# Hybrid layer with attention, recurrent and pooling branches and a sixteen-expert mixture

A Trainium2 kernel in Tile, and a series of changes to it. Each change is traced through the code, then its result is given.

The kernel normalises 512 tokens of width 1024, projects them into several branches, merges these into `x1` in SBUF and routes every token to experts. A Python loop over `NE` = 16 expert slots streams weights through the `wb` buffers. The first `NL` = 8 slots use high/low operand pairs and return rows through `YE` and `gather`, while the other eight run in pairs whose rows `back` adds to `x1` by a selection matmul. PSUM pool `ps2` has six slots of tag `b` and two of tag `x0`; semaphores and slot releases are generated from the tile accesses, while in the expert loop and after it, up to `s_man.close()`, `manual_schedule` keeps PE, and at the end VectorE, in the order of the code. Rows beyond an expert's capacity are computed under `tc.If(many > 0)` in a `For_i` loop, after which the final norm is written again.

## The inputs

The reference program's inputs, by name, type and shape:

~~~text
x: float32 [1, 512, 1024]
norm1_g: float32 [1, 1024]
w_in: float32 [1, 1024, 7960]
gm_norm_g: float32 [1, 512]
gm_ws: float32 [1, 4, 128, 128]
gm_b: float32 [1, 4, 128]
conv_w: float32 [1, 4, 512]
conv_b: float32 [1, 512]
lru_wa: float32 [1, 8, 64, 64]
lru_ba: float32 [1, 512]
lru_wx: float32 [1, 8, 64, 64]
lru_bx: float32 [1, 512]
lru_lambda: float32 [1, 512]
cmp_pe: float32 [1, 2, 32, 64]
cmp_w1: float32 [1, 2, 2, 2048, 64]
cmp_w2: float32 [1, 2, 2, 64, 64]
pool_w: float32 [1, 4, 128, 128]
pool_scale: float32 [1, 512]
w_branch: float32 [1, 4, 512, 1024]
w_out: float32 [1, 1024, 1024]
norm2_g: float32 [1, 1024]
router_w_group: float32 [1, 1024, 4]
router_b_group: float32 [1, 4]
router_w_expert: float32 [1, 1024, 16]
router_b_expert: float32 [1, 16]
moe_w_gate: float32 [1, 16, 1024, 512]
moe_w_up: float32 [1, 16, 1024, 512]
moe_w_down: float32 [1, 16, 512, 1024]
final_norm_g: float32 [1024]
~~~

## The kernel

This version passes the check below. Parts that the changes do not touch are left out, as marked.

~~~python
from collections import deque
from contextlib import ExitStack
import concourse.bass as bass
import concourse.tile as tile
from concourse import mybir
from concourse.bass import ds
from concourse._compat import with_exitstack
FT = mybir.dt.float32
FR = mybir.dt.float32r
BF = mybir.dt.bfloat16
I32 = mybir.dt.int32
U32 = mybir.dt.uint32
AF = mybir.ActivationFunctionType
OP = mybir.AluOpType
AX = mybir.AxisListType
PSUM = bass.MemoryType.PSUM
DRAM = bass.MemoryType.DRAM
NEG = -1e30
EPS = 1e-6
EX = dict(uv=3500, lt=3000, xd=0, lru=2000, c1=0, c2=0, mix=0, rb=0, kc=0, v=2000)
FILL = 4400
ORDER = ("kc kc hid ws kvc v c v v v c q q u c u u u xd mix c xd pool mix "
         "mix xd mix pool xd pool rb rb lru rb lru rb lru gb gb pool gb lru gb")
WARM = (30, 6, 6, 2, 0)
class Stream:
    def __init__(self, ahead=2):
        self.todo, self.ready, self.ahead = deque(), deque(), ahead
        self.run, self.heavy, self.credit = None, 0, 0
    def add(self, mm, prep=None, post=None):
        self.todo.append((prep, mm, post))
    def pull(self):
        while self.todo and (self.heavy < self.ahead or not self.todo[0][0]):
            prep, mm, post = self.todo.popleft()
            self.heavy += prep is not None
            self.ready.append((prep() if prep else None, mm, post))
# ... lines 36 to 53 left out
    def fill(self, ns):
        self.credit += ns
        while self.credit > 0:
            c = self.step()
            if not c:
                self.credit = 0
                return
            self.credit -= c
    def until(self, have):
        while not have():
            if not self.step():
                return
    def drain(self):
        while self.step():
            pass
@with_exitstack
def hybrid_layer_kernel(ctx, tc, x, norm1_g, w_in, gm_norm_g, gm_ws, gm_b, conv_w, conv_b, lru_wa,
# ... lines 71 to 75 left out
    V, A, PE, G, S = nc.vector, nc.scalar, nc.tensor, nc.gpsimd, nc.sync
    dbg = dbg or {}
    T, D, KD, NT = 512, 1024, 8, 4
    NE, CAP, FE = 16, 128, 512
    NF, NL, HC = 3, 8, 64
    YS, NONE = NL * CAP, 4096
    C_U, C_V, C_GB, C_RB, C_Q, C_KV, C_XD, C_MG = 0, 512, 1024, 1536, 2048, 2560, 3352, 3864
    MM = 216
    def bcast(ap, n):
        return bass.AP(tensor=ap.tensor, offset=ap.offset, ap=[[0, 128], [1, n]])
    consts = ctx.enter_context(tc.tile_pool(name="consts", bufs=1, side="left"))
    dram = ctx.enter_context(tc.tile_pool(name="dram", bufs=1, space=DRAM))
    HN = dram.tile([T, D], FT, name="HN")
    YE = dram.tile([YS, D], FT, name="YE")
    def const(shape, dtype, name):
        return consts.tile(shape, dtype, name=name)
    raw = ctx.enter_context(tc.tile_pool(name="raw", bufs=3, side="left"))
    hl = ctx.enter_context(tc.tile_pool(name="hl", bufs=3, side="left"))
    small = ctx.enter_context(tc.tile_pool(name="small", bufs=4, side="left"))
    rsm = ctx.enter_context(tc.tile_pool(name="rsm", bufs=2, side="left"))
    s_man = ctx.enter_context(ExitStack())
    s_man.enter_context(tc.manual_schedule(engines={PE.engine}))
    def split(hi, lo, src):
        A.activation(hi, src, AF.Copy)
        return V.tensor_tensor(lo, src, hi.bitcast(FT), op=OP.subtract)
    def mm3(o, w, xx, first, last):
        PE.matmul(o, w[0], xx[0], start=first, stop=False)
        PE.matmul(o, w[0], xx[1], start=False, stop=False)
        PE.matmul(o, w[1], xx[0], start=False, stop=last)
    def pair(shape, pool=None):
# ... lines 106 to 109 left out
        for nm in ("hi", "lo"):
            t = (pool or hl).tile([128, 1024], FR, name=nm)[:, :n]
            r.append(t.rearrange("p (k f) -> p k f", k=shape[1]))
        return r
    def mmb():
        return ps.tile([128, T], FT, name="mm", bufs=3)
    def atb():
        return ps.tile([128, T], FT, name="at", bufs=4)
    nT = ctx.enter_context(tc.tile_pool(name="nT", bufs=1, side="left"))
    nh = nT.tile([128, KD, T], FR, name="nh")
    nl = nT.tile([128, KD, T], FR, name="nl")
    s_y = ExitStack()
    yp = s_y.enter_context(tc.tile_pool(name="yp", bufs=1, side="left"))
    y = {b: yp.tile([128, 4, T], FT, name=f"y{b}") for b in "dbca"}
    s_pc = ExitStack()
    pcp = s_pc.enter_context(tc.tile_pool(name="pcp", bufs=1, side="right"))
    def pconst(shape, dtype, name):
        return pcp.tile(shape, dtype, name=name)
    s_pre = ExitStack()
    pre = s_pre.enter_context(tc.tile_pool(name="pre", bufs=1, side="right"))
    xin = pre.tile([128, NT, D], FT, name="xin")
    xr = x[0].rearrange("(t p) d -> p t d", p=128)
    g1r = pre.tile([KD, 128], FT, name="g1r")
# ... lines 133 to 135 left out
    def load_cols(c0, n, parts=1):
        r = raw.tile([128, 2048], FT, name="raw")[:, :KD * n].rearrange("p (k f) -> p k f", k=KD)
        m = n // parts
        for i in range(0, n, m):
            S.dma_start(r[:, :, i:i + m], w_in[0, :, c0 + i:c0 + i + m].rearrange("(k p) f -> p k f", p=128))
        return r
# ... lines 142 to 164 left out
    def sumsq(dst, src, junk):
        A.activation(junk, src, AF.Square, accum_out=dst)
    def mean_sq(dst, ssq, n):
        V.tensor_scalar(dst, ssq, 1.0 / n, EPS, op0=OP.mult, op1=OP.add)
    def rstd(dst, ssq, n):
        m = small.tile([128, 4], FT, name="ms")
        w = dst.shape[1]
        mean_sq(m[:, :w], ssq, n)
        G.tensor_tensor(dst, m[:, :w], mh[:, :w], op=OP.pow)
# ... lines 174 to 177 left out
    ps0 = s_ps0.enter_context(tc.tile_pool(name="ps0", bufs=1, space=PSUM))
    xt = [ps0.tile([128, T], FT, name=f"xt{k}") for k in range(KD)]
    def warm(n):
        for _ in range(n):
            PE.transpose(xt[-2][:, 384:], ident, ident)
    def norm_s(t):
        junk = pre.tile([128, D], FT, name="junk", bufs=2)
        sumsq(ss1[:, t:t + 1], xin[:, t], junk)
        rstd(rs1[:, t:t + 1], ss1[:, t:t + 1], D)
    def norm_t(t):
        n = D if t + 1 < NT else D // 2
        V.tensor_scalar(xin[:, t, :n], xin[:, t, :n], rs1[:, t:t + 1], None, op0=OP.mult)
        if n < D:
            A.activation(xin[:, t, n:], xin[:, t, n:], AF.Copy, scale=rs1[:, t:t + 1])
        for k in range(KD):
            PE.transpose(xt[k][:, t * 128:(t + 1) * 128], xin[:, t, k * 128:(k + 1) * 128], ident)
    def norm_k(k):
        A.activation(nh[:, k], xt[k], AF.Copy, scale=g1c[:, k:k + 1])
        V.scalar_tensor_tensor(nl[:, k], xt[k], g1c[:, k:k + 1], nh[:, k].bitcast(FT), op0=OP.mult, op1=OP.subtract)
# ... lines 197 to 202 left out
    MZ = pconst([128, T], FT, "MZ")
# ... lines 204 to 211 left out
    def params():
        p = mmb()
        PE.transpose(p[:64, :64], pe_in, ident[:64, :64])
        PE.transpose(p[:, 64:100], prow, ident[:36, :36])
        for g in range(2):
            V.tensor_copy(pe_sb[g * 64:(g + 1) * 64], p[:64, :64].rearrange("p (c l r) -> p c r l", c=2, r=2))
        V.tensor_copy(prm, p[:, 64:100])
# ... lines 219 to 249 left out
    def t2(name="t2", bufs=13):
        return wk.tile([128, T], FT, name=name, bufs=bufs)
    def wtile(pieces):
        hi, lo = pair([128, KD, 128])
        o = 0
        for r, c, w in pieces:
            split(hi[:, :, o:o + w], lo[:, :, o:o + w], r()[:, :, c:c + w])
            o += w
        return hi, lo
    def proj(st, pieces, post, bank):
        def mm(w):
            p = bank()
            for k in range(KD):
                mm3(p, (w[0][:, k], w[1][:, k]), (nh[:, k], nl[:, k]), k == 0, k == KD - 1)
                yield 3 * MM
            return p
        st.add(mm, lambda: wtile(pieces), post)
# ... lines 267 to 291 left out
    def later(c0, n):
        h = []
        def get():
            if not h:
                h.append(load_cols(c0, n))
            return h[0]
        return get
    def have(r):
        return lambda: r
    def q_post(pr):
        def f(p):
            Q[pr] = t2("qT", 4)
            A.activation(Q[pr], p, AF.Copy)
        return f
    Q = {}
# ... lines 307 to 323 left out
    wk = s_p1.enter_context(tc.tile_pool(name="wk", bufs=1, side="right", reuse_waits="tile"))
    psA = ExitStack()
    ps = psA.enter_context(tc.tile_pool(name="ps1", bufs=1, space=PSUM, reuse_waits="tile"))
    vs = wk.tile([128, NT, 256], FT, name="vs")
    ga = wk.tile([128, NT, 24], FT, name="ga")
    w2bd = wk.tile([128, 2, 128], FT, name="w2bd")
    kcbd = wk.tile([128, 2, 64], FT, name="kcbd")
    vcbd = wk.tile([128, 2, 2, 128], FT, name="vcbd")
    hid = wk.tile([128, 2, 32], FT, name="hid")
# ... lines 333 to 363 left out
    def k_split(g, p):
        KH = [wk.tile([128, T], FR, name=f"KH{a}") for a in range(2)]
        KL = [wk.tile([128, T], FR, name=f"KL{a}") for a in range(2)]
# ... lines 367 to 373 left out
    def k1_post(p):
        k1 = t2("k1", 1)
        A.activation(k1, p, AF.Copy)
        KK[1] = k1
    def q_split(pr):
        qs = []
        for h in range(2):
            r_, o_ = slice(h * 64, h * 64 + 64), slice(64 - h * 64, 128 - h * 64)
            q = wk.tile([128, T], FR, name="QS", bufs=2)
# ... lines 383 to 396 left out
    def hid_post(p):
        A.activation(hid[:, :, :31], p[:, :64].rearrange("p (c n) -> p c n", c=2)[:, :, :31], AF.Gelu_apprx_tanh)
    def kvc_mm(_):
        p = mmb()
        PE.matmul(p[:, :31], w2bd[:, 0], hid[:, 0, :31], start=True, stop=True)
        PE.matmul(p[:31, 128:256], hid[:, 1, :31], w2bd[:, 1], start=True, stop=True)
        yield 2 * MM
        return p
    def kvc_post(p):
        for g in range(2):
            gs = slice(g * 64, g * 64 + 64)
            for h in range(2):
                V.tensor_copy(kcbd[h * 64:h * 64 + 64, g, h * 32:h * 32 + 31], p[gs, :31])
            for j in range(4):
                A.activation(vcbd[j * 32:j * 32 + 31, g, j // 2, (j % 2) * 64:(j % 2) * 64 + 64],
                             p[:31, 128 + g * 64:128 + g * 64 + 64], AF.Copy)
    pcTs = {}
    def cmp_jobs(g):
# ... lines 415 to 423 left out
        def post1(p):
            pc = t2().rearrange("p (i h n) -> p i h n", i=NT, h=4)
            mx = wk.tile([128, NT, 4], FT, name="cmx", bufs=2)
            sm = wk.tile([128, NT, 4], FT, name="csm", bufs=2)
# ... lines 428 to 438 left out
        def mm2(_):
            p = mmb()
            for i in range(NT):
                PE.transpose(p[:, i * 128:(i + 1) * 128], h["pc"][:, i].rearrange("p h n -> p (h n)"), ident)
            yield 2 * MM
            return p
        def post2(p):
            pcTs[g] = t2("pcT", 2)
            A.activation(pcTs[g], p, AF.Copy)
            return EX["c2"]
# ... lines 449 to 459 left out
    def w1_prep():
        for c in range(2):
            w1.append(raw.tile([128, 2048], FT, name="raw").rearrange("p (g l e) -> p g l e", g=2, l=16))
            S.dma_start(w1[c], cmp_w1[0, c].rearrange("g (l p) e -> p g l e", p=128))
        return w1
# ... lines 465 to 467 left out
    vss = small.tile([128, 4], FT, name="vss", bufs=1)
    vrs = small.tile([128, 4], FT, name="vrs", bufs=1)
    def proj_v(h):
        o = []
        def prep(q):
            hi, lo = pair([128, 4, 256])
            split(hi, lo, r_v[h]()[:, 4 * q:4 * q + 4])
            return hi, lo
# ... lines 476 to 491 left out
        def post(o):
            for i in range(2):
                d = y["b"][:, 2 * i:2 * i + 2, h * 256:h * 256 + 256]
                A.activation(d, o[i].rearrange("p (t f) -> p t f", t=2), AF.Copy)
            return EX["v"]
# ... lines 497 to 508 left out
    def u_post(g):
        def f(p):
            A.activation(y["a"][:, g], p, AF.Copy)
            if g == 3:
                return uv_gelu()
        return f
    def mix_mm(g):
        def f(_):
            p = mmb()
            for n in range(NT):
                PE.matmul(p[:, n * 128:(n + 1) * 128], vg[n][:, g * 128:(g + 1) * 128], wsT[:, g], start=True,
                          stop=True)
            yield 4 * MM
            return p
        return f
    def mix_post(g):
        def f(p):
            m = t2().rearrange("p (n t) -> p n t", n=NT)
            V.tensor_tensor(m, p.rearrange("p (n t) -> p n t", n=NT), bsb[:, g, None, :].to_broadcast([128, NT, 128]),
                            op=OP.add)
            V.tensor_tensor(y["a"][:, g], m.rearrange("p n t -> p (n t)"), y["a"][:, g], op=OP.mult)
            return EX["mix"]
        return f
    def ws_prep():
        wsr = t2().rearrange("p (g t) -> p g t", g=4)
        S.dma_start(wsr, gm_ws[0].rearrange("g t s -> t g s"))
        S.dma_start(bsb.rearrange("p g t -> p (g t)"), bcast(gm_b[0], 512))
        return wsr
    def ws_mm(wsr):
        V.tensor_tensor(wsr, wsr, lower[:, None, :].to_broadcast([128, 4, 128]), op=OP.mult)
        p = mmb()
        for g in range(4):
            PE.transpose(p[:, g * 128:(g + 1) * 128], wsr[:, g], ident)
        yield 2 * MM
        return p
    def ws_post(p):
        A.activation(wsT.rearrange("p g t -> p (g t)"), p, AF.Copy)
# ... lines 546 to 548 left out
    pw = wk.tile([128, 4, 128], FT, name="pw")
    S.dma_start(pw, pool_w[0].rearrange("g i j -> i g j"))
    wab = wk.tile([128, 2, 4, 128], FT, name="wab")
# ... lines 552 to 555 left out
    PO = {}
    def xd_post(gi):
        def f(p):
            w = 2 << gi
            X = t2()
# ... lines 561 to 569 left out
            f_ = small.tile([128, 16], FT, name="pf")
# ... lines 571 to 575 left out
    def pool_mm(gi):
        def f(_):
            p = mmb()
            PE.matmul(p, pw[:, gi], PO[gi], start=True, stop=True)
            yield 4 * MM
            return p
        return f
    def pool_post(gi):
        return lambda p: A.activation(y["d"][:, gi], p, AF.Copy, scale=psc[:, gi:gi + 1])
    XC, TH, BB = {}, {}, {}
# ... lines 586 to 596 left out
    def gb_post(c):
        def f(p):
            ge = t2()
            A.activation(ge, p, AF.Gelu_apprx_tanh)
            GE[c] = ge
            if scanned:
                gate(c)
        return f
    GE, scanned = {}, []
    def gate(c):
        V.tensor_tensor(y["b"][:, c], BB[c][2], GE[c], op=OP.mult)
# ... lines 608 to 669 left out
    def att_s(n):
        g, u, i, a = units[n]
        N = 128 * (i + 1)
        KH, KL = KK[g]
# ... lines 674 to 680 left out
    def att_max(n):
        g, u, i, a = units[n]
        N = 128 * (i + 1)
        d = U[n]
        mx = small.tile([128, 2], FT, name="mx", bufs=4)
        d["sm"] = small.tile([128, 2], FT, name="sm", bufs=4)
# ... lines 687 to 695 left out
    def att_norm(n):
        g, u, i, a = units[n]
        N = 128 * (i + 1)
# ... lines 699 to 704 left out
    def att_t(n):
        g, u, i, a = units[n]
        N = 128 * (i + 1)
# ... lines 708 to 718 left out
    def att_v(n):
# ... lines 720 to 722 left out
        if (i, a) == (0, 0):
            accs[pr] = ps.tile([128, T], FT, name="acc", bufs=1)
# ... lines 725 to 735 left out
    NU = len(units)
# ... lines 737 to 762 left out
    ps = ctx.enter_context(tc.tile_pool(name="ps2", bufs=1, space=PSUM, reuse_waits="tile"))
    def bank(tag="b", bufs=6):
        return ps.tile([128, T], FT, name=tag, bufs=bufs)
    rt = ctx.enter_context(tc.tile_pool(name="rt", bufs=1, side="right", reuse_waits="tile"))
    hl2 = ctx.enter_context(tc.tile_pool(name="hl2", bufs=1, side="right", reuse_waits="tile"))
    wbx = ctx.enter_context(tc.tile_pool(name="wbx", bufs=1, side="right", reuse_waits="tile"))
    xmp = ctx.enter_context(tc.tile_pool(name="xmp", bufs=1, side="right", reuse_waits="tile"))
    xm = xmp.tile([128, NT * D], FT, name="xm")
    macc = xm.rearrange("p (k t) -> p k t", k=KD)
    x1 = xm.rearrange("p (t d) -> p t d", t=NT)
    mgp = ctx.enter_context(tc.tile_pool(name="mgp", bufs=1, side="right", reuse_waits="tile"))
    mhl = [mgp.tile([128, 2, KD, 128], FR, name=f"m{t}") for t in range(NT)]
    s_ac = ExitStack()
    acp = s_ac.enter_context(tc.tile_pool(name="acp", bufs=1, side="right", reuse_waits="tile"))
    s_wl = ExitStack()
    wo = []
    def wo_load(hf, q):
        r = raw.tile([128, 2048], FT, name="raw").rearrange("p (k f) -> p k f", k=4)
        S.dma_start(r, w_out[0, q * 512:q * 512 + 512, hf * 512:hf * 512 + 512].rearrange("(k p) f -> p k f", p=128))
        for k in range(0, 4, 2):
            d = slice(4 * q + k, 4 * q + k + 2)
            split(wo[hf][0][:, d], wo[hf][1][:, d], r[:, k:k + 2])
    order = "dbca"
    for bi, b in enumerate(order):
        br = "abcd".index(b)
        yh = acp.tile([128, 4, T], FR, name="yh", bufs=1)
        yl = acp.tile([128, 4, T], FR, name="yl", bufs=1)
# ... lines 790 to 793 left out
        if bi == 3:
            s_y.close()
            wlp = s_wl.enter_context(tc.tile_pool(name="wlp", bufs=1, side="left", reuse_waits="tile"))
            wo.append([wlp.tile([128, KD, 512], FR, name=n) for n in ("woh", "wol")])
            wo.append([nh, nl])
        for dblk in range(2):
            r_wb = (wbx.tile([128, 2048], FT, name="wbx") if bi + dblk else raw.tile([128, 2048], FT, name="raw"))
# ... lines 801 to 803 left out
            for d2 in range(2):
# ... lines 805 to 809 left out
                for d1 in range(2):
# ... lines 811 to 815 left out
                    tg = acp.tile([128, T], FT, name="tg", bufs=2)
# ... lines 817 to 826 left out
                    if not bi + dt_:
                        V.memset(acp.tile([128, 64], FT, name="gap"), 0.0)
# ... lines 829 to 836 left out
    wop = s_wo.enter_context(tc.tile_pool(name="wop", bufs=1, side="right", reuse_waits="tile"))
    for q in range(2):
        wo_load(1, q)
    wb = [[raw.tile([128, 2048], FT, name="raw")] for _ in range(3)] + [[wbx.tile([128, 2048], FT, name="wbx")]]
    def hl_pair(pool):
        return [pool.tile([128, 1024], FT, name=n) for n in ("hi", "lo")]
# ... lines 843 to 847 left out
    g2b = wop.tile([128, D], FT, name="g2b")
    G.dma_start(g2b, bcast(norm2_g[0], D))
    fgc = rt.tile([128, KD], FT, name="fgc")
    g2c = wop.tile([128, KD], FT, name="g2c")
    wr = wop.tile([128, KD, 24], FT, name="wr")
    br_ = wop.tile([128, 24], FT, name="br")
# ... lines 854 to 863 left out
    e16_i = wop.tile([128, 16], I32, name="e16_i")
    G.iota(e16_i, pattern=[[1, 16]], base=0, channel_multiplier=0)
    e16 = wop.tile([128, 16], FT, name="e16")
    V.tensor_copy(e16, e16_i)
    g16_i = wop.tile([128, 4, 4], I32, name="g16_i")
    G.iota(g16_i, pattern=[[1, 4], [0, 4]], base=0, channel_multiplier=0)
    g16 = wop.tile([128, 16], FT, name="g16")
    V.tensor_copy(g16, g16_i.rearrange("p a b -> p (a b)"))
    du_i = wop.tile([128, NT, 2], I32, name="du_i")
    G.iota(du_i, pattern=[[128, NT], [0, 2]], base=1, channel_multiplier=1)
    idx = rt.tile([128, NT, 2], I32, name="idx")
    ow = rt.tile([128, NT, 2, NE], FT, name="ow")
    pcs, ovs = [rt.tile([128, NT, 2], FT, name=n) for n in ("pcs", "ovs")]
    lz = rt.tile([128, 2, NT, 2], FT, name="lz")
    efs, rows = lz[:, 0], lz[:, 1]
    V.tensor_copy(rows, du_i)
    V.memset(rsm.tile([128, 32], FT, name="gap"), 0.0)
    cnt = rt.tile([128, 16], I32, name="cnt")
    cmax = rt.tile([128, 1], I32, name="cmax")
    ws = rt.tile([128, NE], FT, name="ws")
    Msel = [rt.tile([128, 16], BF, name=f"Msel{t}") for t in range(NT)]
    ss2 = wop.tile([128, NT, 2], FT, name="ss2")
    rs2 = rt.tile([128, NT], FT, name="rs2")
    nw = [0]
    def wload(ap, h):
        ws = wb[nw[0] % len(wb)]
        nw[0] += 1
        n, m = 2048 // len(ws), ap.shape[0] // 256 // len(ws)
        src = ap.rearrange("(k p) f -> p k f", p=128)
        for i, w in enumerate(ws):
            k = (h * len(ws) + i) * m
            S.dma_start(w.rearrange("p (k f) -> p k f", k=m), src[:, k:k + m])
        return [w[:, j:j + 1024] for w in ws for j in range(0, n, 1024)]
# ... lines 897 to 906 left out
    order += [(moe_w_down, s, h) for h in range(2) for s in (NE - 1, NE - 2)]
    assert len(order) == 6 * NE
    ready, loaded, used = deque(), deque(), [0, set()]
    wreg = {}
    def load(n):
        while nw[0] < min(n, len(order)):
            w, s, h = order[nw[0]]
            i = 2 * nw[0]
            if s >= NF and s not in wreg:
                wreg[s] = S.value_load(cnt[0:1, s:s + 1], min_val=NF, max_val=NE - 1)
            a = w[0, s] if s < NF else w[0, ds(wreg[s], 1)].rearrange("o k f -> (o k) f")
            loaded.extend((i + j, s < NL, v) for j, v in enumerate(wload(a, h)))
    def done(i):
        used[1].add(i)
        while used[0] in used[1]:
            used[0] += 1
        load(len(wb) + used[0] // 2)
    def feed(ahead=2):
        while loaded and len(ready) < ahead:
            i, big, w = loaded.popleft()
            ready.append((i, gsplit(w) if big else w))
            if big:
                done(i)
# ... lines 930 to 932 left out
    def wo_mm(t, hf):
        p = bank()
        for k in range(KD):
            mm3(p, (mhl[t][:, 0, k], mhl[t][:, 1, k]), (wo[hf][0][:, k], wo[hf][1][:, k]), k == 0, k == KD - 1)
            yield
        xs = x1[:, t, hf * 512:hf * 512 + 512]
        V.scalar_tensor_tensor(xs, p, 0.5, xs, op0=OP.mult, op1=OP.add)
        jk = wop.tile([128, 512], FT, name="jk2", bufs=2)
        sumsq(ss2[:, t, hf:hf + 1], xs, jk)
    XS, MS = {}, {}
    def r_t(t, q):
        p = bank()
        for k in range(4):
            c = (q * 4 + k) * 128
            PE.transpose(p[:, k * 128:(k + 1) * 128], x1[:, t, c:c + 128], ident)
        dst = xTb[t % 2][:, q * 4:q * 4 + 4].rearrange("p k t -> p (k t)")
        A.activation(dst, p, AF.Copy)
    def sm(n, w):
        return rsm.tile([128, w], FT, name=n)
    def r_mm(t):
        p = bank()
        for k in range(KD):
            PE.matmul(p[:, :24], xTb[t % 2][:, k], wr[:, k], start=k == 0, stop=k == KD - 1)
        return p
    def r_rs(t):
        s2 = sm("s2", 1)
        V.tensor_tensor(s2, ss2[:, t, 0:1], ss2[:, t, 1:2], op=OP.add)
        rstd(rs2[:, t:t + 1], s2, D)
    def r_top(t, p):
# ... lines 962 to 966 left out
        gi8 = rsm.tile([128, 8], U32, name="gi8")
# ... lines 968 to 975 left out
        ei8 = rsm.tile([128, 8], U32, name="ei8")
# ... lines 977 to 980 left out
        OH = rsm.tile([128, 2, 16], FT, name="OH")
# ... lines 982 to 987 left out
    def r_h2(t, behind=None):
        h2 = h2b[t]
        with tc.issue_after(behind) if behind else ExitStack():
            V.scalar_tensor_tensor(h2, x1[:, t], rs2[:, t:t + 1], g2b, op0=OP.mult, op1=OP.mult)
        G.dma_start(HN[t * 128:t * 128 + 128], h2)
        HH2[t] = h2
    HH2, SEL, PP = {}, {}, {}
    def r_pos(t):
        OH, ef, lg, g8, e8, o0 = XS[t]
        p = PP[t] = bank()
        for tt in range(t):
            PE.matmul(p[:, :16], ones, Msel[tt], start=tt == 0, stop=False)
        PE.matmul(p[:, :16], upper, Msel[t], start=t == 0, stop=True)
        sel = wop.tile([128, 128], FT, name="sel", bufs=4)
        V.tensor_scalar(sel, slot, p[:, 0:1], o0, op0=OP.is_equal, op1=OP.mult)
        SEL[t] = sel
    def r_idx(t):
# ... lines 1005 to 1012 left out
        V.tensor_scalar(ng, g8[:, 0:1], -1.0, None, op0=OP.mult)
        A.activation(e4, lg[:, :4], AF.Exp, bias=ng, accum_out=gs)
        V.tensor_tensor(wd, e8[:, 1:2], e8[:, 0:1], op=OP.subtract)
        A.activation(ed, wd, AF.Exp)
# ... lines 1017 to 1020 left out
        V.tensor_tensor(ow[:, t], OH, w_[:, :, None].to_broadcast([128, 2, 16]), op=OP.mult)
    x0 = [bank("x0", 2), bank("x0", 2)]
    def disp(t, ks=range(KD)):
        sel, h2 = SEL[t], HH2[t]
        for k in ks:
            PE.matmul(x0[k // 4][:, (k % 4) * 128:(k % 4 + 1) * 128], h2[:, k * 128:(k + 1) * 128], sel, start=t == 0 and k % 4 == 0, stop=t == NT - 1,
                      skip_group_check=True)
    def run(g, n=99):
        for _ in range(n):
            if next(g, 0) == 0:
                return
# ... lines 1032 to 1034 left out
    wbp = ctx.enter_context(tc.tile_pool(name="wbp", bufs=1, side="left", reuse_waits="tile"))
    wb += [[wbp.tile([128, 2048], FT, name=f"wb{i}")] for i in range(4)]
    load(len(wb))
    pend = []
    for t in range(NT):
# ... lines 1040 to 1045 left out
        wb.append([mgp.tile([128, 2048], FT, name=f"m{t}")])
# ... lines 1047 to 1050 left out
        pend = [lambda t=t: r_t(t, 0), no, lambda t=t: (r_t(t, 1), r_rs(t)), no,
                lambda t=t: (r_top(t, r_mm(t)), r_h2(t, MS[t])), no, no,
                ] + ([lambda t=t: (r_pos(t - 1), r_idx(t - 1))] if t else [])
    r_t(3, 0)
    disp(0, range(4))
# ... lines 1056 to 1065 left out
    for t in (2, 3):
        with tc.issue_after(MS[3]):
            r_idx(t)
    pcnt = bank()
    for t in range(NT):
        PE.matmul(pcnt[:, :16], ones, Msel[t], start=t == 0, stop=t == NT - 1)
    s_wo.close()
    ep = ctx.enter_context(tc.tile_pool(name="ep", bufs=2, side="right", reuse_waits="tile"))
    def x_tile(i, n, dt=FR):
        return ep.tile([128, KD, 128], dt, name=f"X{n}{i}", bufs=1)
    def h_tile(n, dt=FR):
        return ep.tile([128, 4, 128], dt, name=f"H{n}", bufs=1)
    XQ = [[x_tile(i, n) for n in "HL"] for i in range(2)]
    HQ = [h_tile(n) for n in "HL"]
    Ht = [ep.tile([128, FE], FT, name=f"H{i}", bufs=1) for i in range(2)]
    ng, after = [0], []
    def gsplit(w):
        k = 2 * (ng[0] % 4)
        ng[0] += 1
        hi, lo = nh[:, k:k + 2], nl[:, k:k + 2]
        with tc.issue_after(after[0]) if after else ExitStack():
            split(hi.rearrange("p k f -> p (k f)"), lo.rearrange("p k f -> p (k f)"), w)
        return hi, lo
    def xsplit(q, p):
        XH, XL = q
        for i in range(2):
            s = split(XH[:, i * 4:i * 4 + 4].rearrange("p k t -> p (k t)"),
                      XL[:, i * 4:i * 4 + 4].rearrange("p k t -> p (k t)"), p[i])
        return s
    def xt(X, q):
        ps_ = []
        for i in range(2):
            p = bank()
            for k in range(4):
                c = (i * 4 + k) * 128
                PE.transpose(p[:, k * 128:(k + 1) * 128], X[:, c:c + 128], ident)
            ps_.append(p)
        xsplit(q, ps_)
        return q
    def up_mm(p, q, g, j):
        for k in range(2):
            mm3(p, (q[0][:, 2 * j + k], q[1][:, 2 * j + k]), (g[0][:, k], g[1][:, k]), j + k == 0, j == 3 and k == 1)
    def h_tr(H):
        p = bank()
        for k in range(4):
            PE.transpose(p[:, k * 128:(k + 1) * 128], H[:, k * 128:(k + 1) * 128], ident)
        HH, HL = HQ
        split(HH.rearrange("p k t -> p (k t)"), HL.rearrange("p k t -> p (k t)"), p)
        return HH, HL
    def dn_mm(po, hq, g, j):
        for hf in range(2):
            mm3(po[hf], (hq[0][:, j], hq[1][:, j]), (g[0][:, hf], g[1][:, hf]), j == 0, j == 3)
    def take():
        i, g = ready.popleft()
        feed()
        return g
    def raw_piece():
        feed()
        r = ready.popleft()
        feed()
        return r
    Yt = hl_pair(hl)
    Xt = hl_pair(hl) + hl_pair(hl2)
    Yt.append(Xt.pop())
    KEYS, CB, xl = [], {}, {}
    tw = Ht[1][:, :256].rearrange("p (i e) -> p i e", e=32)
    def x_load(s):
        i = s - 1 if s < NL else NL - 1 + (s - NL) // 2
        at = CB["id"][:, 0, s:s + 1] if s < NL else CB["id"][:, 1, (s - NL) // 2:(s - NL) // 2 + 1]
        G.indirect_dma_start(out=Xt[i % 3], out_offset=None, in_=HN, in_offset=bass.IndirectOffsetOnAxis(ap=at, axis=0),
                             bounds_check=T - 1, oob_is_err=False)
        return Xt[i % 3]
    def places():
# ... lines 1139 to 1142 left out
        for k, d, n in ((key, cnt[:, NF:NL], NL - NF), (nk, cnt[:, NL:], NE - NL)):
            v8 = sm("g8", 8)
            i8 = rsm.tile([128, 8], U32, name="gi8")
            V.max(v8, k[:, NF:])
            V.max_index(i8, v8, k[:, NF:])
            V.tensor_scalar(d, i8[:, :n], float(NF), None, op0=OP.add)
            v.append(v8)
        KEYS.extend((key, nk, *v))
    def row_table():
        r = tw[:, :, 16:]
        V.tensor_tensor(r, slot[:, None, :16].to_broadcast([128, 8, 16]),
                        efs.rearrange("p t c -> p (t c)")[:, :, None].to_broadcast([128, 8, 16]), op=OP.is_equal)
        V.tensor_tensor(r, r, rows.rearrange("p t c -> p (t c)")[:, :, None].to_broadcast([128, 8, 16]), op=OP.mult)
        V.tensor_copy(tw[:, :, :16], ow.rearrange("p t c e -> p (t c) e"))
    def place_rows(p):
        key, nk, v1, v2 = KEYS
        wp, wd = sm("pen", 16), sm("e8", 8)
        fl = rsm.tile([128, 2, 16], FT, name="OH")
        it = CB["id"] = rsm.tile([128, 2, 16], I32, name="OH")
        V.tensor_scalar(it[:, 0, 1:NF], p[:, 17:16 + NF], -1.0, 0.0, op0=OP.add, op1=OP.max)
        for s in range(1, NF):
            xl[s] = x_load(s)
        V.tensor_copy(ws, p[:, :NE])
        V.tensor_copy(fl[:, 0], p[:, 16:32])
        V.tensor_copy(wp[:, :NF], ws[:, :NF])
        for k, v, o, n in ((key, v1, NF, NL - NF), (nk, v2, NL, NE - NL)):
            f, g = [Ht[1][:, c:c + 16 * n].rearrange("p (a b) -> p a b", b=16) for c in (256, 384)]
            V.tensor_tensor(f, k[:, None, :].to_broadcast([128, n, 16]), v[:, :n, None].to_broadcast([128, n, 16]),
# ... lines 1171 to 1179 left out
        for h in range(2):
            r, c = slice(h * HC, h * HC + HC), slice(NL + 1 - h, NE, 2)
            V.tensor_copy(it[r, 1, :4], it[:HC, 0, c])
            V.tensor_copy(wd[r, :4], wp[:HC, c])
        CB[0], CB[1] = wp, wd
    def token_rows():
        key = KEYS[0]
        blk, cap = sm("po", 16), sm("po", 16)
        n = NE - NF
        f = Ht[0][:, 256:256 + n * n].rearrange("p (a b) -> p a b", b=n)
        V.tensor_tensor(f, key[:, None, NF:].to_broadcast([128, n, n]), key[:, NF:, None].to_broadcast([128, n, n]),
# ... lines 1191 to 1219 left out
    def nextx(e):
        n = e + 1
        if n < NL:
            q[n] = xt(xl[n], XQ[n % 2])
        else:
            d = x_tile(0, "HL"[(n - NL) // 2 % 2], FT)
            for a in range(2):
                p = bank()
                for k in range(4):
                    c = (a * 4 + k) * 128
                    PE.transpose(p[:, k * 128:(k + 1) * 128], xl[n][:, c:c + 128], ident)
                o = d[:, a * 4:a * 4 + 4].rearrange("p k t -> p (k t)")
                (A.activation(o, p, AF.Copy) if a else V.tensor_copy(o, p))
            for h in range(2):
                q[n + 1 - h] = d[:, :, h * HC:h * HC + HC]
        m = n + XA - 1 if n < NL else n + 2 * (XA - 1)
        if m >= NL > n:
            m = NL + 2 * (m - NL)
        if m < NE:
            xl[m] = x_load(m)
    feed()
    q = {0: XQ[0]}
    after.append(xsplit(q[0], x0).ins)
    with tc.issue_after(after[0]):
        places()
        row_table()
    A.activation(small.tile([128, 1], FT, name="sil"), q[0][0][:, 4, :1].bitcast(FT), AF.Silu)
    XA = 3
# ... lines 1248 to 1251 left out
    after.clear()
    pgu, H, hq, Y, YQ = {}, {}, {}, {}, []
    def run_up(k, e, js):
        if js[0] == 0:
            pgu[k] = bank()
        for j in js:
            up_mm(pgu[k], q[e], take(), j)
        if js[-1] == 3 and k == "U":
            V.tensor_tensor(H[e], H[e], pgu[k], op=OP.mult)
        elif js[-1] == 3:
            H[e] = Ht[e % 2]
            A.activation(H[e], pgu[k], AF.Silu)
    def h_half(e, s):
        p = bank()
        for c in range(2):
            PE.transpose(p[:, c * 128:(c + 1) * 128], H[e][:, s * 256 + c * 128:s * 256 + c * 128 + 128], ident)
        o = [v[:, 2 * s:2 * s + 2].rearrange("p k t -> p (k t)") for v in HQ]
        split(o[0], o[1], p[:, :256])
    def up_halves(e):
        g, p, n = [], [bank(), bank()], [0, 0]
        for s, j in ((0, 0), (0, 1), (1, 0), (0, 2), (0, 3), (1, 1), (1, 2), (1, 3)):
            if j == len(g):
                feed(1)
                g.append(ready.popleft()[1])
            up_mm(p[s][:, :256], q[e], [v[:, :, s * 256:s * 256 + 256] for v in g[j]], j)
            n[s] += 1
# ... lines 1278 to 1284 left out
    def run_dn(e, mid=None):
        po = [bank("x0", 2) for _ in range(2)]
        for j in range(4):
            dn_mm(po, hq[e], take(), j)
            if mid and not j:
                mid()
        Y[e] = Yt[e % 3]
        for hf in range(2):
            A.activation(Y[e][:, hf * 512:hf * 512 + 512], po[hf], AF.Copy, scale=(CB[0] if e else ws)[:, e:e + 1])
        G.dma_start(YE[e * CAP:e * CAP + CAP], Y[e])
    def s_up(k, e, js):
        if js[0] == 0:
            pgu[k] = bank()
        p = pgu[k]
        for j in js:
            i, w = raw_piece()
            for k2 in range(2):
                for h in range(2):
                    PE.matmul(p[h * HC:h * HC + HC, :256], q[e][:, 2 * j + k2],
                              w[:, k2 * 512 + h * 256:k2 * 512 + h * 256 + 256], start=j + k2 == 0,
                              stop=j == 3 and k2 == 1, skip_group_check=True)
            done(i)
        if js[-1] == 3 and k == "U":
            V.tensor_tensor(H[e], H[e], p[:, :256], op=OP.mult)
        elif js[-1] == 3:
            H[e] = Ht[e % 2][:, :256]
            A.activation(H[e], p[:, :256], AF.Silu)
    def s_tr(e):
        p = bank()
        for c in range(2):
            PE.transpose(p[:, c * 128:c * 128 + 128], H[e][:, c * 128:c * 128 + 128], ident)
        d = h_tile("HL"[e % 2], FT)[:, :2]
        A.activation(d.rearrange("p k t -> p (k t)"), p[:, :256], AF.Copy)
        hq[e] = [d[:, j % 2, j // 2 * HC:j // 2 * HC + HC] for j in range(4)]
    def pair_dn(i):
        po = [bank("x0", 2) for _ in range(2)]
        feed(8)
        r = [ready.popleft() for _ in range(8)]
        for j in range(4):
            v = [r[j // 2 * 4 + 2 * h + j % 2] for h in range(2)]
            for hf in range(2):
                for h in range(2):
                    PE.matmul(po[hf][h * HC:h * HC + HC], hq[NL + 2 * i + 1 - h][j],
                              v[h][1][:, hf * 512:hf * 512 + 512], start=j == 0, stop=j == 3, skip_group_check=True)
            for k, _ in v:
                done(k)
        YQ[:] = [x_tile(1, n).rearrange("p k f -> p (k f)") for n in "HL"]
        w = CB[1][:, i:i + 1]
        for hf in range(2):
            c = slice(hf * 512, hf * 512 + 512)
            A.activation(YQ[0][:, c], po[hf], AF.Copy, scale=w)
            V.scalar_tensor_tensor(YQ[1][:, c], po[hf], w, YQ[0][:, c].bitcast(FT), op0=OP.mult, op1=OP.subtract)
    PT, WT = [], []
    def pair_sel(i):
        if not i:
            PT.append(Yt[0].rearrange("p (a t s) -> p a t s", a=2, t=NT))
            WT.append(hl2.tile([128, 1024], FR, name="lo").rearrange("p (a t) -> p a t", a=2))
        d, w, r = PT[0][:, i % 2], WT[0][:, i % 2], sm("g8", 8).rearrange("p (t c) -> p t c", c=2)
        V.tensor_scalar(r, rows, -128.0 * (3 - i), None, op0=OP.add)
        for t in range(NT):
            V.tensor_scalar(d[:, t], slot, r[:, t, 0:1], None, op0=OP.is_equal)
            V.scalar_tensor_tensor(d[:, t], slot, r[:, t, 1:2], d[:, t], op0=OP.is_equal, op1=OP.add)
        p = bank()
        for t in range(NT):
            PE.transpose(p[:, t * 128:(t + 1) * 128], d[:, t], ident)
        A.activation(w, p, AF.Copy)
        return w
    def back(w, t):
        for hf in range(2):
            p = bank()
            c = slice(hf * 512, hf * 512 + 512)
            for j in range(2):
                PE.matmul(p, w[:, t * 128:(t + 1) * 128], YQ[j][:, c], start=j == 0, stop=j == 1)
            V.tensor_tensor(x1[:, t, c], x1[:, t, c], p, op=OP.add)
    def gather():
        for c in range(2):
            for t in range(NT):
                G.indirect_dma_start(out=x1[:, t], out_offset=None, in_=YE, compute_op=OP.add,
                                     in_offset=bass.IndirectOffsetOnAxis(ap=idx[:, t, c:c + 1], axis=0),
                                     bounds_check=YS - 1, oob_is_err=False)
    for e in range(NE):
        up, i = run_up if e < NL else s_up, (e - NL) // 2
        up("G", e, range(4) if e < 2 else range(2))
        if e == 0:
            p = bank()
            for k in range(2 * NT):
                PE.matmul(p[:, :32], ph[:, k], tw[:, k], start=k == 0, stop=k == 2 * NT - 1)
# ... lines 1372 to 1376 left out
        if e > 1:
            if e <= NL:
                hq[e - 1] = h_tr(H[e - 1])
            else:
                s_tr(e - 1)
            up("G", e, range(2, 4))
        if e < NL or (e - NL) % 2 and e + 1 < NE:
            nextx(e)
        if e == NL - 1:
# ... lines 1386 to 1388 left out
        if e == NL:
            gather()
        if e > NL and (e - NL) % 2 == 0:
            pair_dn(i - 1)
        up("U", e, range(4))
        if e >= NL and (e - NL) % 2:
            wsel = pair_sel(i)
        elif e > NL:
            for t in range(NT):
                back(wsel, t)
    s_tr(NE - 1)
    old = [w[0] for w in (wb[i % len(wb)] for i in range(len(order), len(order) + len(wb))) if len(w) == 1]
    fgb = old[0][:, :D]
    def final_g():
        for h in range(2):
            p = bank()
            for k in range(4):
                PE.matmul(p[:, k * 128:k * 128 + 128], fgc[:, 4 * h + k, None].to_broadcast([128, 128]), ident,
                          start=True, stop=True)
            A.activation(fgb[:, h * 512:h * 512 + 512], p, AF.Copy)
    pair_dn(3)
    FN = {}
    fin = [w[:, h * D:h * D + D] for w in old[1:4] for h in range(2)]
    def norm_s(t):
        s3 = small.tile([128, 2], FT, name="s3")
        for h in range(2):
            c = slice(h * 512, h * 512 + 512)
            A.activation(fin[4 + t % 2][:, c], x1[:, t, c], AF.Square, scale=1.0 / 32, accum_out=s3[:, h:h + 1])
        FN[t] = s3
    def norm_r(t):
        s3, r3 = FN[t], small.tile([128, 1], FT, name="r3")
        V.tensor_scalar(r3, s3[:, 0:1], EPS, s3[:, 1:2], op0=OP.add, op1=OP.add)
        A.activation(r3, r3, AF.Sqrt)
        V.reciprocal(r3, r3)
        FN[t] = r3
    def put(t):
        o = fin[t]
        for h in range(2):
            c = slice(h * 512, h * 512 + 512)
            V.scalar_tensor_tensor(o[:, c], x1[:, t, c], FN[t], fgb[:, c], op0=OP.mult, op1=OP.mult)
            S.dma_start(out[0, t * 128:(t + 1) * 128, c], o[:, c])
    s_man.enter_context(tc.manual_schedule(engines={V.engine}))
    final_g()
    sq = small.tile([128, 1], FT, name="sq")
    A.activation(sq, fgb[:, :1], AF.Square)
    A.activation(sq, sq, AF.Sqrt)
    for t in range(NT):
        back(wsel, t)
        norm_s(t)
        if t:
            norm_r(t - 1)
        if t > 1:
            put(t - 2)
    put(2)
    norm_r(3)
    put(3)
    s_man.close()
    many = nc.values_load(cmax[0:1, 0:1], min_val=0, max_val=16 * T)
    with tc.If(many > 0):
        V.tensor_tensor(ow, ow, ovs[:, :, :, None].to_broadcast([128, NT, 2, NE]), op=OP.mult)
        Xf = hl_pair(hl)
        XQ = [[x_tile(i, n) for n in "HL"] for i in range(2)]
        HQ[:] = [h_tile(n) for n in "HL"]
        with tc.For_i(0, NE, 1) as e:
            ws = [[wload(w[0, ds(e, 1)].rearrange("o k f -> (o k) f"), h) for h in range(2)]
                  for w in (moe_w_gate, moe_w_up, moe_w_down)]
            for c, t in [(c, t) for c in range(2) for t in range(NT)]:
                X = Xf[t % 2]
                S.dma_start(X, HN[t * 128:t * 128 + 128])
                q_ = xt(X, XQ[t % 2])
                gu = [bank() for _ in range(2)]
                for i in range(2):
                    for j in range(4):
                        up_mm(gu[i], q_, gsplit(ws[i][j // 2][j % 2]), j)
                H_ = Ht[t % 2]
                A.activation(H_, gu[0], AF.Silu)
                V.tensor_tensor(H_, H_, gu[1], op=OP.mult)
                hq_ = h_tr(H_)
                po = [bank("x0", 2) for _ in range(2)]
                for j in range(4):
                    dn_mm(po, hq_, gsplit(ws[2][j // 2][j % 2]), j)
                for hf in range(2):
                    xs = x1[:, t, hf * 512:hf * 512 + 512]
                    V.scalar_tensor_tensor(xs, po[hf], ow[:, t, c, ds(e, 1)], xs, op0=OP.mult, op1=OP.add)
        S.dma_start(fgb, bcast(final_norm_g, D))
        for t in range(NT):
            norm_s(t)
            norm_r(t)
            put(t)
_INS = ['x', 'norm1_g', 'w_in', 'gm_norm_g', 'gm_ws', 'gm_b', 'conv_w', 'conv_b', 'lru_wa', 'lru_ba', 'lru_wx',
# ... lines 1479 to 1481 left out
_OUTS = [((1, 512, 1024), 'float32')]
def kernel(**inputs):
# ... lines 1484 to 1487 left out
    from concourse.bass_utils import run_bass_kernel_spmd as _run
    nc = _bacc.Bacc("TRN2", target_bir_lowering=False, num_devices=1)
    arrays, args = {}, []
    for name in _INS:
        a = _np.ascontiguousarray(inputs[name])
        arrays[f"in_{name}_dram"] = a
        args.append(nc.dram_tensor(f"in_{name}_dram", a.shape, _mybir.dt.from_np(a.dtype), kind="ExternalInput").ap())
    for i, (shape, dtype) in enumerate(_OUTS):
        dt = _mybir.dt.from_np(_np.dtype(dtype))
        args.append(nc.dram_tensor(f"out_{i}_dram", shape, dt, kind="ExternalOutput").ap())
# ... lines 1498 to 1503 left out
~~~

## The check

Each version is built for the chip and then run in the instruction-level simulator with its race detector on. The run must end, and the outputs must be finite and agree with the reference within bounds. A version can fail by a data race (a PSUM bank conflict among them), a semaphore race, a deadlock, NaN or inf, wrong values, a read of memory that it has not written, or a refusal by the build. The simulator fills memory that was never written with NaN and refuses most reads of bytes that still belong to an earlier tile. Tile gives a tile its slot at its first write; tiles of one tag take their slots in the order in which the code first writes them, while other ready work may be reordered; a deadlock over slots is found when the kernel is built.

## Change 1, to the kernel above

This one passes the check and is taken as given; later changes start from it.

~~~diff
--- before.py
+++ after.py
@@ -1334,6 +1334,18 @@
             c = slice(hf * 512, hf * 512 + 512)
             A.activation(YQ[0][:, c], po[hf], AF.Copy, scale=w)
             V.scalar_tensor_tensor(YQ[1][:, c], po[hf], w, YQ[0][:, c].bitcast(FT), op0=OP.mult, op1=OP.subtract)
+    XB, XP = [], {}
+    def x1_split():
+        XB.append(WT[0][:, 0, :128])
+        A.activation(XB[0], ident, AF.Copy)
+        XB.extend(v.rearrange("p (t a) f -> p t (a f)", t=NT) for v in (nh, nl))
+        for t in range(NT):
+            split(XB[1][:, t], XB[2][:, t], x1[:, t])
+    def x1_mm(t):
+        XP[t] = [bank() if t + 1 < NT else bank("x0", 2) for _ in range(2)]
+        for hf, p in enumerate(XP[t]):
+            for v in XB[1:]:
+                PE.matmul(p, XB[0], v[:, t, hf * 512:hf * 512 + 512], start=v is XB[1], stop=False)
     PT, WT = [], []
     def pair_sel(i):
         if not i:
@@ -1351,11 +1363,12 @@
         return w
     def back(w, t):
         for hf in range(2):
-            p = bank()
+            p = XP[t][hf] if t in XP else bank()
             c = slice(hf * 512, hf * 512 + 512)
             for j in range(2):
-                PE.matmul(p, w[:, t * 128:(t + 1) * 128], YQ[j][:, c], start=j == 0, stop=j == 1)
-            V.tensor_tensor(x1[:, t, c], x1[:, t, c], p, op=OP.add)
+                PE.matmul(p, w[:, t * 128:(t + 1) * 128], YQ[j][:, c], start=t not in XP and j == 0, stop=j == 1)
+            if t not in XP:
+                V.tensor_tensor(x1[:, t, c], x1[:, t, c], p, op=OP.add)
     def gather():
         for c in range(2):
             for t in range(NT):
@@ -1413,7 +1426,7 @@
         s3 = small.tile([128, 2], FT, name="s3")
         for h in range(2):
             c = slice(h * 512, h * 512 + 512)
-            A.activation(fin[4 + t % 2][:, c], x1[:, t, c], AF.Square, scale=1.0 / 32, accum_out=s3[:, h:h + 1])
+            A.activation(fin[4 + t % 2][:, c], XP[t][h] if XP else x1[:, t, c], AF.Square, scale=1.0 / 32, accum_out=s3[:, h:h + 1])
         FN[t] = s3
     def norm_r(t):
         s3, r3 = FN[t], small.tile([128, 1], FT, name="r3")
@@ -1425,7 +1438,7 @@
         o = fin[t]
         for h in range(2):
             c = slice(h * 512, h * 512 + 512)
-            V.scalar_tensor_tensor(o[:, c], x1[:, t, c], FN[t], fgb[:, c], op0=OP.mult, op1=OP.mult)
+            V.scalar_tensor_tensor(o[:, c], XP[t][h] if XP else x1[:, t, c], FN[t], fgb[:, c], op0=OP.mult, op1=OP.mult)
             S.dma_start(out[0, t * 128:(t + 1) * 128, c], o[:, c])
     s_man.enter_context(tc.manual_schedule(engines={V.engine}))
     final_g()
~~~

## Change 2, on top of change 1

~~~diff
--- before.py
+++ after.py
@@ -1409,6 +1409,8 @@
         elif e > NL:
             for t in range(NT):
                 back(wsel, t)
+        if e == NE - 2:
+            x1_split()
     s_tr(NE - 1)
     old = [w[0] for w in (wb[i % len(wb)] for i in range(len(order), len(order) + len(wb))) if len(w) == 1]
     fgb = old[0][:, :D]
@@ -1419,6 +1421,9 @@
                 PE.matmul(p[:, k * 128:k * 128 + 128], fgc[:, 4 * h + k, None].to_broadcast([128, 128]), ident,
                           start=True, stop=True)
             A.activation(fgb[:, h * 512:h * 512 + 512], p, AF.Copy)
+    final_g()
+    for t in range(NT - 1):
+        x1_mm(t)
     pair_dn(3)
     FN = {}
     fin = [w[:, h * D:h * D + D] for w in old[1:4] for h in range(2)]
@@ -1438,7 +1443,7 @@
         o = fin[t]
         for h in range(2):
             c = slice(h * 512, h * 512 + 512)
-            V.scalar_tensor_tensor(o[:, c], XP[t][h] if XP else x1[:, t, c], FN[t], fgb[:, c], op0=OP.mult, op1=OP.mult)
+            V.scalar_tensor_tensor(o[:, c], x1[:, t, c], FN[t], fgb[:, c], op0=OP.mult, op1=OP.mult)
             S.dma_start(out[0, t * 128:(t + 1) * 128, c], o[:, c])
     s_man.enter_context(tc.manual_schedule(engines={V.engine}))
     final_g()
@@ -1446,6 +1451,8 @@
     A.activation(sq, fgb[:, :1], AF.Square)
     A.activation(sq, sq, AF.Sqrt)
     for t in range(NT):
+        if t + 1 == NT:
+            x1_mm(t)
         back(wsel, t)
         norm_s(t)
         if t:
@@ -1457,10 +1464,13 @@
     put(3)
     s_man.close()
     many = nc.values_load(cmax[0:1, 0:1], min_val=0, max_val=16 * T)
+    XP.clear()
     with tc.If(many > 0):
+        for t in range(NT):
+            back(wsel, t)
         V.tensor_tensor(ow, ow, ovs[:, :, :, None].to_broadcast([128, NT, 2, NE]), op=OP.mult)
         Xf = hl_pair(hl)
-        XQ = [[x_tile(i, n) for n in "HL"] for i in range(2)]
+        XQ = [[x_tile(0, n) for n in "HL"]] * 2
         HQ[:] = [h_tile(n) for n in "HL"]
         with tc.For_i(0, NE, 1) as e:
             ws = [[wload(w[0, ds(e, 1)].rearrange("o k f -> (o k) f"), h) for h in range(2)]
~~~

The change seeds PSUM with `x1` before the last `back`, calls `final_g` early as well, points `put` at `x1`, and adds `back` and a shared `XQ` pair under `tc.If`. Two things are to be checked: whether `x1` holds the last pair's rows when `put` reads it, and whether the later `final_g` can get `bank()` slots while `XP` holds its tiles.

The four entries of `XP` are filled by `x1_mm`: `t` = 0, 1, 2 before `pair_dn(3)`, and `t` = 3 inside the final loop. In each `back(wsel, t)` of that loop `t` is therefore in `XP`, and `if t not in XP:` skips the `V.tensor_tensor` into `x1`. `put` reads `x1[:, t, c]`, which lacks the last pair's rows. That is a fault of values, and it would show only in a kernel that can be built.

Tag `b` has 6 slots. The three early `x1_mm` calls take two each, so 6 are held, and each pair stays live until the `A.activation` of `norm_s(t)` has read it. The later `final_g()` opens a new `bank()` tile before the loop and finds 0 free. A slot returns only after `norm_s(t)`, which needs the matmuls of `back(wsel, t)`. PE is under `tc.manual_schedule(engines={PE.engine})` until `s_man.close()`, so those matmuls stand behind the matmuls of `final_g`, which wait for the slot. The circle is closed, and the build meets it before any value is computed.

Verdict: it deadlocks.

Result: the version deadlocked.

~~~text
DeadlockException: Deadlock detected!
Tile b_7489 (needed by I-7490, InstMatmult from kernel.py::1421) is waiting for a slot of tag 'b' (without tag= or offset=, a tile's tag is its name) of pool 'ps2' (bufs=6); all of that tag's slots are held by b_7445, b_7446, b_7451, b_7452, b_7457, b_7458.
If the tiles on a line above must be live at the same time, raise bufs= for their tag or give some of them another tag.
  line 1521, in kernel: with _tile.TileContext(nc) as tc:
~~~

## Change 3, on top of change 1

~~~diff
--- before.py
+++ after.py
@@ -1409,6 +1409,8 @@
         elif e > NL:
             for t in range(NT):
                 back(wsel, t)
+        if e == NE - 2:
+            x1_split()
     s_tr(NE - 1)
     old = [w[0] for w in (wb[i % len(wb)] for i in range(len(order), len(order) + len(wb))) if len(w) == 1]
     fgb = old[0][:, :D]
@@ -1419,6 +1421,9 @@
                 PE.matmul(p[:, k * 128:k * 128 + 128], fgc[:, 4 * h + k, None].to_broadcast([128, 128]), ident,
                           start=True, stop=True)
             A.activation(fgb[:, h * 512:h * 512 + 512], p, AF.Copy)
+    final_g()
+    for t in range(NT - 1):
+        x1_mm(t)
     pair_dn(3)
     FN = {}
     fin = [w[:, h * D:h * D + D] for w in old[1:4] for h in range(2)]
@@ -1441,11 +1446,12 @@
             V.scalar_tensor_tensor(o[:, c], XP[t][h] if XP else x1[:, t, c], FN[t], fgb[:, c], op0=OP.mult, op1=OP.mult)
             S.dma_start(out[0, t * 128:(t + 1) * 128, c], o[:, c])
     s_man.enter_context(tc.manual_schedule(engines={V.engine}))
-    final_g()
     sq = small.tile([128, 1], FT, name="sq")
     A.activation(sq, fgb[:, :1], AF.Square)
     A.activation(sq, sq, AF.Sqrt)
     for t in range(NT):
+        if t + 1 == NT:
+            x1_mm(t)
         back(wsel, t)
         norm_s(t)
         if t:
@@ -1457,7 +1463,10 @@
     put(3)
     s_man.close()
     many = nc.values_load(cmax[0:1, 0:1], min_val=0, max_val=16 * T)
+    XP.clear()
     with tc.If(many > 0):
+        for t in range(NT):
+            back(wsel, t)
         V.tensor_tensor(ow, ow, ovs[:, :, :, None].to_broadcast([128, NT, 2, NE]), op=OP.mult)
         Xf = hl_pair(hl)
         XQ = [[x_tile(i, n) for n in "HL"] for i in range(2)]
~~~

The change accumulates the last `back` onto `x1` in PSUM, moves `final_g` ahead of `pair_dn(3)`, clears `XP` before `tc.If`, and under it repeats `back` into `x1`. Two things are to be checked: whether `XQ`'s `x_tile(1)` tiles can take `YQ`'s slots after `back` reads them under `tc.If`, and whether every `bank()` tile gets a slot while `XP` holds six.

`pair_dn(3)` binds `YQ` to `x_tile(1, n)` tiles, tags `XH1` and `XL1`, and `x_tile` gives each tag `bufs=1`. The repeated `back(wsel, t)` under `tc.If` reads them as `YQ[j][:, c]`. In the same block `XQ = [[x_tile(i, n) for n in "HL"] for i in range(2)]` asks at `i` = 1 for a second tile of each tag, first written by `xsplit` inside `For_i`.

A slot returns after all accessors of its tile, and an If block is scheduled as one unit. `YQ[0]` was written outside the block and is read in it, so its slot returns when the whole block is done. The block is done only after its loop, the loop needs an `XH1` slot, and the single slot is held: 1 of 1. The circle is closed.

The banks hold. The early `final_g` takes two `b` slots before the three early `x1_mm` calls take six; `pair_dn(3)` and the last `x1_mm` use `x0`. `put` reads `XP` for the last time ahead of the block, and `XP.clear()` keeps the block from reading it. The `XH1` circle is enough to stop the build.

Verdict: it deadlocks.

Result: the version deadlocked.

~~~text
DeadlockException: Deadlock detected!
Tile XH1_7612 (needed by I-7616, BassTileLoopBlock from kernel.py::1474) is waiting for a slot of tag 'XH1' (without tag= or offset=, a tile's tag is its name) of pool 'ep' (bufs=1); all of that tag's slots are held by XH1_7481.
If the tiles on a line above must be live at the same time, raise bufs= for their tag or give some of them another tag.
  line 1520, in kernel: with _tile.TileContext(nc) as tc:
~~~

## Change 4, on top of change 1

~~~diff
--- before.py
+++ after.py
@@ -1409,6 +1409,8 @@
         elif e > NL:
             for t in range(NT):
                 back(wsel, t)
+        if e == NE - 2:
+            x1_split()
     s_tr(NE - 1)
     old = [w[0] for w in (wb[i % len(wb)] for i in range(len(order), len(order) + len(wb))) if len(w) == 1]
     fgb = old[0][:, :D]
@@ -1419,6 +1421,9 @@
                 PE.matmul(p[:, k * 128:k * 128 + 128], fgc[:, 4 * h + k, None].to_broadcast([128, 128]), ident,
                           start=True, stop=True)
             A.activation(fgb[:, h * 512:h * 512 + 512], p, AF.Copy)
+    final_g()
+    for t in range(NT - 1):
+        x1_mm(t)
     pair_dn(3)
     FN = {}
     fin = [w[:, h * D:h * D + D] for w in old[1:4] for h in range(2)]
@@ -1441,11 +1446,12 @@
             V.scalar_tensor_tensor(o[:, c], XP[t][h] if XP else x1[:, t, c], FN[t], fgb[:, c], op0=OP.mult, op1=OP.mult)
             S.dma_start(out[0, t * 128:(t + 1) * 128, c], o[:, c])
     s_man.enter_context(tc.manual_schedule(engines={V.engine}))
-    final_g()
     sq = small.tile([128, 1], FT, name="sq")
     A.activation(sq, fgb[:, :1], AF.Square)
     A.activation(sq, sq, AF.Sqrt)
     for t in range(NT):
+        if t + 1 == NT:
+            x1_mm(t)
         back(wsel, t)
         norm_s(t)
         if t:
~~~

The change accumulates the last `back` onto `x1` in PSUM through `XP` and moves `final_g` ahead of `pair_dn(3)`, leaving the `tc.If` body as it was. Two things are to be checked: whether `norm_s` and `put` under `tc.If` read a sum that includes what `For_i` adds to `x1`, and whether `bank()` inside `For_i` can get slots given the last readers of `XP`.

No line empties `XP`, which has four keys after the final loop. Under `tc.If` the expression `XP[t][h] if XP else x1[:, t, c]` therefore selects PSUM again in both `norm_s` and `put`. `XP[t]` holds the split copy of `x1` plus the last pair, whereas `For_i` adds into `xs`, a view of `x1`. With `many > 0` the output would lack the loop's additions. That is a fault of values, and it needs a kernel that runs.

Tag `b` has 6 slots, and `XP[0]`, `XP[1]` and `XP[2]` hold two each. Their last readers are now the `norm_s` and `put` calls under `tc.If`, which stand after `For_i`. Inside the loop `xt` opens with `p = bank()` and finds 0 free. An If block is scheduled as one unit, so tiles written outside it and read in it return their slots when the block is done. The block needs its loop, the loop needs a `b` slot, and all 6 wait for the block. The circle is closed when the kernel is built, so it is met before any wrong value.

Verdict: it deadlocks.

Result: the version deadlocked.

~~~text
DeadlockException: Deadlock detected!
Tile b_7603 (needed by I-7584, BassTileLoopBlock from kernel.py::1471) is waiting for a slot of tag 'b' (without tag= or offset=, a tile's tag is its name) of pool 'ps2' (bufs=6); all of that tag's slots are held by b_7445, b_7446, b_7451, b_7452, b_7457, b_7458.
If the tiles on a line above must be live at the same time, raise bufs= for their tag or give some of them another tag.
  line 1517, in kernel: with _tile.TileContext(nc) as tc:
~~~

## Change 5, on top of change 1

~~~diff
--- before.py
+++ after.py
@@ -1409,6 +1409,8 @@
         elif e > NL:
             for t in range(NT):
                 back(wsel, t)
+        if e == NE - 2:
+            x1_split()
     s_tr(NE - 1)
     old = [w[0] for w in (wb[i % len(wb)] for i in range(len(order), len(order) + len(wb))) if len(w) == 1]
     fgb = old[0][:, :D]
@@ -1419,6 +1421,9 @@
                 PE.matmul(p[:, k * 128:k * 128 + 128], fgc[:, 4 * h + k, None].to_broadcast([128, 128]), ident,
                           start=True, stop=True)
             A.activation(fgb[:, h * 512:h * 512 + 512], p, AF.Copy)
+    final_g()
+    for t in range(NT - 1):
+        x1_mm(t)
     pair_dn(3)
     FN = {}
     fin = [w[:, h * D:h * D + D] for w in old[1:4] for h in range(2)]
@@ -1441,11 +1446,12 @@
             V.scalar_tensor_tensor(o[:, c], XP[t][h] if XP else x1[:, t, c], FN[t], fgb[:, c], op0=OP.mult, op1=OP.mult)
             S.dma_start(out[0, t * 128:(t + 1) * 128, c], o[:, c])
     s_man.enter_context(tc.manual_schedule(engines={V.engine}))
-    final_g()
     sq = small.tile([128, 1], FT, name="sq")
     A.activation(sq, fgb[:, :1], AF.Square)
     A.activation(sq, sq, AF.Sqrt)
     for t in range(NT):
+        if t + 1 == NT:
+            x1_mm(t)
         back(wsel, t)
         norm_s(t)
         if t:
@@ -1457,10 +1463,13 @@
     put(3)
     s_man.close()
     many = nc.values_load(cmax[0:1, 0:1], min_val=0, max_val=16 * T)
+    XP.clear()
     with tc.If(many > 0):
+        for t in range(NT):
+            back(wsel, t)
         V.tensor_tensor(ow, ow, ovs[:, :, :, None].to_broadcast([128, NT, 2, NE]), op=OP.mult)
         Xf = hl_pair(hl)
-        XQ = [[x_tile(i, n) for n in "HL"] for i in range(2)]
+        XQ = [[x_tile(0, n) for n in "HL"]] * 2
         HQ[:] = [h_tile(n) for n in "HL"]
         with tc.For_i(0, NE, 1) as e:
             ws = [[wload(w[0, ds(e, 1)].rearrange("o k f -> (o k) f"), h) for h in range(2)]
~~~

The change accumulates the last `back` onto `x1` in PSUM, moves `final_g` earlier, clears `XP` before `tc.If`, and under it repeats `back` and uses one `XQ` pair twice. Two things are to be checked: whether `YQ` and `wsel` still hold the last pair's values when `back` runs under `tc.If`, and whether each `xt` write to the shared pair waits for the previous `up_mm` reads.

`pair_dn(3)` writes `YQ` into `x_tile(1, n)`, tags `XH1` and `XL1`. Under `tc.If` the new pair is `x_tile(0, n)`, tags `XH0` and `XL0`, so nothing there asks for the slots of `YQ`. `wsel` is `WT[0][:, 1]` from `pair_sel` at `i` = 3, while `x1_split` wrote only `WT[0][:, 0, :128]` of that tile, and `Xf` comes from pool `hl`, not `hl2`. `XP.clear()` makes `back` open a `bank()` with `start` at `j == 0` and add it to `x1`. The earlier `back` skipped that addition, so the last pair enters `x1` once. The six `b` slots of `XP` are free by then, since `put` reads them ahead of the block.

Each loop trip runs eight `(c, t)` steps, all on one pair. In a step `xsplit` writes the pair from ScalarE and VectorE, then 2 × 4 `up_mm` calls read it with 48 matmuls on PE. The next step's writes hit the same tiles, so tracked write-after-read dependencies make them wait for those matmuls, and the barrier at the loop's back edge orders the trips.

Verdict: it passes the check.

Result: the version passed the check.
